# A change to a kernel

A Trainium2 kernel in Tile. Each change is traced through the code before it is run; then its result is given, and at the end why.

## The inputs

From the reference program:

~~~python
D_MODEL = 2048
BATCH = 1
SEQ = 256
DEPTH = 2
CTX_LEN = 256
GRID_W = 64
N_MIXERS = 3
RMS_EPS = 1e-6
F32 = jnp.float32
DN_DK = 128
DN_DV = 128
DN_HK = D_MODEL // 128
DN_HV = 2 * DN_HK
DN_QK = DN_HK * DN_DK
DN_VW = DN_HV * DN_DV
DN_CONV_CH = 2 * DN_QK + DN_VW
DN_CONV_K = 5
DN_CHUNK = 64
DN_PROJ = DN_CONV_CH + DN_VW + 4 * DN_HV
DA_DK = 128
DA_H = D_MODEL // (2 * DA_DK)
DA_QK = 2 * DA_H * DA_DK
DA_VW = DA_H * 2 * DA_DK
DA_PROJ = 2 * DA_QK + 2 * DA_VW
DA_BLOCK = 128
ROPE_THETA = 10000.0
NA_DH = 128
NA_H = D_MODEL // NA_DH
NA_W = NA_H * NA_DH
NA_PROJ = 4 * NA_W
NA_WR = 8
NA_WC = 16
kernel_name = 'hybrid_dit_deltanet_diffattn_natten'
_drawn_inputs = setup_inputs
def setup_inputs(seed: int = 0) -> dict:
    key = jax.random.key(seed)
    ks = iter(jax.random.split(key, 32))
    nrm = lambda shape, scale: jax.random.normal(next(ks), shape, F32) * scale
    n_dn = len(range(0, DEPTH, N_MIXERS))
    n_da = len(range(1, DEPTH, N_MIXERS))
    n_na = len(range(2, DEPTH, N_MIXERS))
    x = nrm((BATCH, SEQ, D_MODEL), 1.0)
    c = nrm((BATCH, D_MODEL), 1.0)
    ctx = nrm((BATCH, CTX_LEN, D_MODEL), 1.0)
    c_ctx = nrm((D_MODEL,), 1.0)
    norm_w = 1.0 + nrm((DEPTH, D_MODEL), 0.02)
    ada_w = nrm((DEPTH, D_MODEL, 3 * D_MODEL), D_MODEL ** -0.5)
    ada_b = nrm((DEPTH, 3 * D_MODEL), 0.02)
    dn_w_in = nrm((n_dn, D_MODEL, DN_PROJ), D_MODEL ** -0.5)
    dn_conv_w = nrm((n_dn, DN_CONV_CH, DN_CONV_K), DN_CONV_K ** -0.5)
    dn_a_log = jnp.log(jax.random.uniform(next(ks), (n_dn, 2, DN_HV), F32, 1.0, 16.0))
    dt = jnp.exp(jax.random.uniform(next(ks), (n_dn, 2, DN_HV), F32, math.log(1e-3), math.log(1e-1)))
    dn_dt_bias = dt + jnp.log(-jnp.expm1(-dt))
    dn_onorm_w = 1.0 + nrm((n_dn, DN_DV), 0.02)
    dn_w_out = nrm((n_dn, DN_VW, D_MODEL), DN_VW ** -0.5)
    da_w_in = nrm((n_da, D_MODEL, DA_PROJ), D_MODEL ** -0.5)
    da_lambda = nrm((n_da, 4, DA_DK), 0.1)
    da_subln_w = 1.0 + nrm((n_da, 2 * DA_DK), 0.02)
    da_w_out = nrm((n_da, DA_VW, D_MODEL), DA_VW ** -0.5)
    na_w_in = nrm((n_na, D_MODEL, NA_PROJ), D_MODEL ** -0.5)
    na_rpb = nrm((n_na, NA_H, 2 * NA_WR - 1, 2 * NA_WC - 1), 0.1)
    na_w_out = nrm((n_na, NA_W, D_MODEL), NA_W ** -0.5)
    final_norm_w = 1.0 + nrm((D_MODEL,), 0.02)
    return {'x': x, 'c': c, 'ctx': ctx, 'c_ctx': c_ctx,
            'norm_w': norm_w, 'ada_w': ada_w, 'ada_b': ada_b,
            'dn_w_in': dn_w_in, 'dn_conv_w': dn_conv_w, 'dn_a_log': dn_a_log, 'dn_dt_bias': dn_dt_bias,
            'dn_onorm_w': dn_onorm_w, 'dn_w_out': dn_w_out,
            'da_w_in': da_w_in, 'da_lambda': da_lambda, 'da_subln_w': da_subln_w, 'da_w_out': da_w_out,
            'na_w_in': na_w_in, 'na_rpb': na_rpb, 'na_w_out': na_w_out,
            'final_norm_w': final_norm_w}
def setup_inputs(seed=0):
    import zlib
    import numpy as np
    out = dict(_drawn_inputs(seed))
    spreads = {}
    factors = {'norm_w': 3.875,
     'dn_onorm_w': 5.545,
     'da_lambda': 7.695,
     'da_subln_w': 8.0,
     'final_norm_w': 2.876}
    for name, (base, spread) in spreads.items():
        noise = np.random.default_rng([zlib.crc32(name.encode()), seed]).standard_normal(out[name].shape)
        drawn = base * np.exp(spread * noise) if base else spread * noise
        out[name] = __import__('jax').numpy.asarray(drawn.astype(out[name].dtype))
    for name, factor in factors.items():
        out[name] = (out[name] * factor).astype(out[name].dtype)
    return out
~~~

## The kernel

This version passes the check below. Parts that the changes do not touch are left out, as marked.

~~~python
import math
from contextlib import ExitStack
import numpy as np
import concourse.bass as bass
import concourse.tile as tile
from concourse import mybir
from concourse._compat import with_exitstack
F32 = mybir.dt.float32
F32R = mybir.dt.float32r
F16 = mybir.dt.float16
BF16 = mybir.dt.bfloat16
AF = mybir.ActivationFunctionType
ALU = mybir.AluOpType
AX = mybir.AxisListType
PSUM = bass.MemoryType.PSUM
DRAM = bass.MemoryType.DRAM
P = 128
T = 512
NCH = 4
US = 129 * P
EPS = 1e-6
LAM_INIT = 0.8 - 0.6 * math.exp(-0.3)
ORDER = ((0, 1, 2, 3), (1, 0, 3, 2))
C_ID, C_ONE, C_TRI, C_GA, C_MAIN = 0, 128, 256, 512, 1024
# ... lines 25 to 49 left out
def body(ctx, tc, D, d, out):
    nc = tc.nc
    KT = D // P
    G = KT
    HV = 2 * KT
    NB = 4 * HV
    DAH = KT // 2
    NU = 2 * HV
    def pool(name, bufs=1, space=None, side=None, **kw):
        if space is not None:
            kw["space"] = space
        if side is not None:
            kw["side"] = side
        return tc.tile_pool(name=name, bufs=bufs, **kw)
# ... lines 64 to 66 left out
    def mm(o, l, r, start=True, stop=True):
        nc.tensor.matmul(o, l, r, start=start, stop=stop)
    cs = cst.tile([P, C_MAIN], F32, name="cs")
# ... lines 70 to 73 left out
    mhalf = cst.tile([P, 8], F32, name="mhalf")
    nc.vector.memset(mhalf, -0.5)
    def rsqrt_small(o, i, n, mul, eps, tag="rs_t"):
        tmp = cst.tile([P, 8], F32, name=tag, tag=tag, bufs=2)
        nc.vector.tensor_scalar(tmp[:, :n], i, mul, eps, ALU.mult, ALU.add)
        nc.gpsimd.tensor_tensor(o, tmp[:, :n], mhalf[:, :n], ALU.pow)
    def load_small(name, shape, src, pl=None):
        t = (pl or cst).tile(shape, F32, name=name)
        nc.sync.dma_start(t, src)
        return t
# ... lines 84 to 86 left out
    ab1 = cst.tile([P, 2, KT], F32, name="ab1")
    nc.vector.tensor_scalar(ab1, ab[:, :, KT:2 * KT], 1.0, None, ALU.add)
    abw = cst.tile([P, 2, KT], F32, name="abw")
    nc.vector.tensor_tensor(abw, ab1, nw, ALU.mult)
    shv = [cst.tile([P, KT, 2], F32, name=f"shv{l}") for l in range(2)]
    scv = [cst.tile([P, KT, 2], F32, name=f"scv{l}") for l in range(2)]
    gtv = [cst.tile([P, KT, 2], F32, name=f"gtv{l}") for l in range(2)]
    def raw_tile(src, nm):
        r = wp.tile([P, 512], F32, tag="raw", name=nm, bufs=4)
        n = src.shape[1]
        nc.sync.dma_start(r[:, :n], src)
        return r
    def ada_put(l, ct, ps, act=False):
        kind, k = divmod(ct, KT)
        o = (shv, scv, gtv)[kind][l][:, k, :]
        if act:
            sc, bi = (nw[:, l, k:k + 1], abw[:, l, k:k + 1]) if kind == 1 else (1.0, ab[:, l, ct:ct + 1])
            nc.scalar.activation(o, ps, AF.Identity, scale=sc, bias=bi)
        elif kind == 1:
            nc.vector.tensor_scalar(o, ps, ab1[:, l, k:k + 1], nw[:, l, k:k + 1], ALU.add, ALU.mult)
        else:
            nc.vector.tensor_scalar(o, ps, ab[:, l, ct:ct + 1], None, ALU.add)
    def ada_part(l, ct, q, cr, acc, NK):
        r = wp.tile([P, NK], F32, tag="ra", name=f"aw{l}_{ct}_{q}", bufs=2)
        nc.scalar.dma_start(r, d["adaw"][l, ct, :, q * NK:(q + 1) * NK])
        for s in range(2):
            pr = wp.tile([P, NK], F32, tag="rp", name=f"rp{l}_{ct}_{q}{s}", bufs=1)
            nc.gpsimd.tensor_tensor(pr, r, cr[:, s], ALU.mult)
            nc.scalar.activation(pr, pr, AF.Copy, accum_out=acc[:, s, q:q + 1])
    def ada_fin(l, ct, acc):
        m = cst.tile([P, 2], F32, name=f"am{l}_{ct}", tag="am", bufs=2)
        nc.vector.tensor_reduce(m, acc, AX.X, ALU.add)
        ada_put(l, ct, m)
    def ada_late(lcs):
        for _ in ada_pieces(lcs):
            pass
    def ada_pieces(lcs):
        NK = 256
        NQ = D // NK
        accs = {lc: cst.tile([P, 2, NQ], F32, name=f"al{lc[0]}_{lc[1]}", tag="al", bufs=5) for lc in lcs}
        for q in range(NQ):
            yield
            cr = wp.tile([P, 2, NK], F32, name=f"cr{lcs[0]}{q}", tag="cr", bufs=2)
            for s in range(2):
                nc.scalar.dma_start(cr[:, s], sc_d[s:s + 1, q * NK:(q + 1) * NK].to_broadcast([P, NK]))
            for lc in lcs:
                ada_part(*lc, q, cr, accs[lc], NK)
        for lc in lcs:
            ada_fin(*lc, accs[lc])
    def ada_load(l, pr, pl, tag, bufs):
        W = 8 * P
        for q in range(2 * D // W):
            r = pl.tile([P, W], F32, tag=tag, name=f"ar{l}_{pr}{q}", bufs=bufs)
            o = q * W % D
            nc.sync.dma_start(r, d["adaw"][l, 2 * pr + q * W // D, :, o:o + W])
            for k in range(W // 256):
                yield r[:, k * 256:(k + 1) * 256]
    def ada_pair(l, pr, rs, ps, pl):
        for kt, r in enumerate(rs):
            j = 32 * (kt % 4)
            mm(ps[j:j + 32, :256], sc2[:, kt, :], r, kt < 4, kt >= KT - 4)
        row = pl.tile([P, 256], F32, tag="arow", name=f"arow{l}_{pr}", bufs=1)
        nc.scalar.copy(row, ps[:, :256])
        for hf in range(2):
            mm(ps[:, 256 + 2 * hf:258 + 2 * hf], row[:, hf * P:(hf + 1) * P], sel4)
        for hf in range(2):
            ada_put(l, 2 * pr + hf, ps[:, 256 + 2 * hf:258 + 2 * hf], True)
    def split(hi, lo, src, lo_eng="pool"):
        nc.scalar.copy(hi, src)
        e = nc.gpsimd if lo_eng == "pool" else nc.vector
        e.tensor_tensor(lo, src, hi.bitcast(F32), ALU.subtract)
    dve_lo = [False]
    step_ = [256]
    def w_pieces(src, nm):
        n = src.shape[1]
        sub = 512
        ss = step_[0]
        for q in range(n // sub):
            r = raw_tile(src[:, q * sub:(q + 1) * sub], f"{nm}r{q}")
            for e in range(0, sub, ss):
                hi, lo = (wp.tile([P, ss], F32R, tag=f"w{x}", name=f"{nm}{x}{q}{e}", bufs=3) for x in ("hi", "lo"))
                split(hi, lo, r[:, e:e + ss], "dve" if dve_lo[0] and q % 2 == 0 else "pool")
                yield q * sub + e, ss, hi, lo
    def rstd_rows(acc, ntok, ptile, dg):
        nt = ntok // P
        ps = ptile()
        for i in range(nt):
            mm(ps[:, i:i + 1], acc[:, i * P:(i + 1) * P], ones[:, 0:1])
        rt = cst.tile([P, 4], F32, name="rr_t", bufs=2)
        rsqrt_small(rt[:, :nt], ps[:, :nt], nt, 1.0 / D, EPS)
        nc.vector.tensor_tensor(dg[:, :nt], ident.unsqueeze(1).to_broadcast([P, nt, P]),
                                rt[:, :nt].unsqueeze(2).to_broadcast([P, nt, P]), ALU.mult)
        ps2 = ptile()
        mm(ps2[:, :ntok], ones, dg[:, :nt].rearrange("p a b -> p (a b)"))
        return ps2[:, :ntok]
    def make_h(x, kt, rrow, l, hhi, hlo, tmp, eng):
        t = tmp.tile([P, T], F32, tag="mh", name=f"mh{l}_{kt}", bufs=2)
        for s, xs in enumerate(x):
            sl = slice(s * 256, (s + 1) * 256)
            eng.tensor_tensor(t[:, sl], xs, rrow[:, sl], ALU.mult)
            nc.scalar.activation(t[:, sl], t[:, sl], AF.Identity,
                                 bias=shv[l][:, kt, s:s + 1], scale=scv[l][:, kt, s:s + 1])
        nc.scalar.copy(hhi[:, kt, :], t)
        nc.vector.tensor_tensor(hlo(kt), t, hhi[:, kt, :].bitcast(F32), ALU.subtract)
    yd = dram.tile([HV, P, T], F32, name="yd")
    xs_d = dram.tile([KT, P, T], F32, name="xs_d")
    sc_d = dram.tile([2, D], F32, name="sc_d")
    mb_d = [dram.tile([8, US], F16, name=f"mb_d{i}") for i in range(2)]
    tu_d = [[dram.tile([8, US], F16, name=f"tu_d{i}{j}") for j in range(2)] for i in range(2)]
    gc_d = dram.tile([NCH, NU, P], F32, name="gc_d")
    hp = pool("hp", reuse_waits="tile")
    hpool = hp.__enter__()
    hhi = hpool.tile([P, KT, T], F32R, name="hhi")
    hlo = {}
    def hl(kt):
        if kt not in hlo:
            hlo[kt] = hpool.tile([P, T], F32R, tag="hlo", name=f"hlo{kt}", bufs=KT)
        return hlo[kt]
    psm_cm = pool("psm", space=PSUM, reuse_waits="tile")
    psm = psm_cm.__enter__()
    def pt_(tag, bufs):
        return psm.tile([P, T], F32, tag=tag, name=tag, bufs=bufs)
    pj = lambda: pt_("pj", 2)
    tr = lambda: pt_("tr", 1)
    iv = lambda: pt_("iv", 2)
    gq = lambda: pt_("gq", 1)
    def sb():
        return psm.tile([P, 2, 2, P], F32, tag="sb", name="sb", bufs=1)
    def so():
        return psm.tile([P, 2, 2, P], F32, tag="so", name="so", bufs=1)
    gp_cm = pool("gp", side="right")
    gp = gp_cm.__enter__()
    gct, eg, kd, egl, lnb = (gp.tile([P, NCH, 2, HV], F32, name=n) for n in ("gct", "eg", "kd", "egl", "lnb"))
    zt = gp.tile([P, P], F16, name="zt")
    nc.vector.memset(zt, 0.0)
    t0_cm = pool("t0", reuse_waits="tile")
    t0 = t0_cm.__enter__()
    HKT = KT // 2
    sc2 = t0.tile([P, KT, 32], F32, name="sc2")
    nc.vector.memset(sc2, 0.0)
    cth = t0.tile([P, KT, 2], F32, name="cth")
    nc.scalar.activation(cth, cT, AF.Tanh, scale=0.5)
    nc.vector.scalar_tensor_tensor(cth, cth, 1.0, cT, ALU.add, ALU.mult)
    nc.vector.tensor_scalar(sc2[:, :, 0:2], cth, 0.5, None, ALU.mult)
    sel4 = t0.tile([P, 2], F32, name="sel4")
    nc.vector.tensor_reduce(sel4, ident.rearrange("p (j s) -> p s j", s=32)[:, :2, :], AX.X, ALU.add)
    W2 = 2 * D // P
    rc = gp.tile([P, W2], F32, name="rc")
    nc.sync.dma_start(rc, d["crow"].rearrange("s (p i) -> (s p) i", i=W2))
    rth = t0.tile([P, W2], F32, name="rth")
    nc.scalar.activation(rth, rc, AF.Tanh, scale=0.5)
    nc.vector.scalar_tensor_tensor(rc, rth, 1.0, rc, ALU.add, ALU.mult)
    nc.vector.tensor_scalar(rc, rc, 0.5, None, ALU.mult)
    ta_cm = pool("ta", reuse_waits="tile")
    EARLY = [("ba", d["wba"], so()), ("k0", d["win"][0, 1], pj()), ("q0", d["win"][0, 0], pj())]
    if NB < P:
        EARLY = EARLY[1:]
    early = {n: (ps if len(ps.shape) == 2 else ps.rearrange("p a b i -> p (a b i)")) for n, _, ps in EARLY}
    hh = lambda kt: hhi[:, kt, :]
    SK = 2
    acc0 = t0.tile([P, T], F32, name="acc0")
    rrow0 = t0.tile([P, T], F32, name="rrow0")
    xt = [hpool.tile([P, T], F32, tag="hlo", name=f"xt{kt}", bufs=KT) for kt in range(KT)]
    ta = ta_cm.__enter__()
    with tc.high_priority():
        for kt in range(KT):
            nc.sync.dma_start(xt[kt], d["xT"][:, kt])
        nc.scalar.activation(acc0, xt[0], AF.Square)
        for kt in range(1, KT):
            sq = ta.tile([P, T], F32, tag="mh", name=f"sq{kt}", bufs=2)
            nc.scalar.activation(sq, xt[kt], AF.Square)
            nc.vector.tensor_tensor(acc0, acc0, sq, ALU.add)
        nc.scalar.copy(rrow0, rstd_rows(acc0, T, iv, ta.tile([P, 4, P], F32, name="rr_dg0")))
        np_ = 0
        for k0 in range(0, KT, SK):
            for kind in range(2):
                pr = kind * HKT + k0 // 2
                ada_pair(0, pr, ada_load(0, pr, ta, "ar", 8), (gq, tr)[np_ % 2](), ta)
                np_ += 1
            for kt in range(k0, k0 + 2):
                make_h((xt[kt][:, 0:256], xt[kt][:, 256:512]), kt, rrow0, 0, hhi, hl, ta, nc.gpsimd)
            for n, src, _ in EARLY:
                w = SK * P
                r = ta.tile([P, w], F32, tag="er", name=f"e{n}r{k0}", bufs=6)
                nc.sync.dma_start(r, src[:, k0 * P:k0 * P + w])
                hi = ta.tile([P, w], F32R, tag="eh", name=f"e{n}h{k0}", bufs=6)
                lo = ta.tile([P, w], F32R, tag="el", name=f"e{n}l{k0}", bufs=6)
                split(hi, lo, r)
                for k in range(SK):
# ... lines 276 to 280 left out
        ta_cm.__exit__(None, None, None)
        convw = load_small("convw", [P, 4 * KT, 5], d["convw"], gp)
        adt = load_small("adt", [P, 2, 2, HV],
                         d["adt"].to_broadcast([P, NB]).rearrange("p (k d h) -> p k d h", k=2, d=2), gp)
    t0_cm.__exit__(None, None, None)
    lv = cst.tile([P, 3, P], F32, name="lv")
    nc.sync.dma_start(lv, d["consts"][:, C_LV + 4 * P:C_LV + 7 * P].rearrange("p (l i) -> p l i", l=3))
    e16 = cst.tile([P, 16, 16], F32, name="e16")
# ... lines 289 to 293 left out
    onw_h = cst.tile([P, 1], F32, name="onw_h")
    nc.vector.tensor_scalar(onw_h, onw, 0.5, None, ALU.mult)
    sw_h = cst.tile([P, 2], F32, name="sw_h")
# ... lines 297 to 312 left out
    def gates(ps):
        sh = [P, NCH, 2, HV]
        HOME = dict(t1="at0", bt="at0", e1="at1", u1="at1", w1="at2", t0="at2", e0="O0", u0="O0", w0="O1", g="O1",
                    raw="x", be="x", beta="y", kt="y", baT="S", r0="kx", r1="ma", ea="gt_ea", z="at0")
        homes = {}
        def tl(name, shape):
            h = HOME[name]
            tag, bufs = h.rstrip("012"), {"a": 3, "O": 2}.get(h[0], 1)
            if len(shape) != 4 or shape[1] != NCH:
                return dl.tile(shape, F32, name="gt_" + name, tag=tag, bufs=bufs)
            if h not in homes:
                homes[h] = [dl.tile([P, 2] + sh[1:], F32, name="gt_" + h, tag=tag, bufs=bufs), 0]
            t, k = homes[h]
            homes[h][1] += 1
            return t[:, k]
        if ps is None:
# ... lines 329 to 332 left out
            bh = dl.tile([P, KT, P], F32R, name="bh", tag="th", bufs=2)
            bl = dl.tile([P, KT, P], F32R, name="bl", tag="th", bufs=2)
            split(bh, bl, z)
            ps = so().rearrange("p a b i -> p (a b i)")
            for kt in range(KT):
                mm(ps, bh[:, kt, :], hh(kt), kt == 0, False)
                mm(ps, bh[:, kt, :], hl(kt), False, False)
                mm(ps, bl[:, kt, :], hh(kt), False, kt == KT - 1)
        baT = tl("baT", [P, T])
        nc.vector.tensor_copy(baT, ps)
        pt = gq()
        for c in range(NCH):
            nc.tensor.transpose(pt[:, c * P:(c + 1) * P], baT[:, c * P:(c + 1) * P], ident)
        ba = pt.rearrange("p (c x) -> p c x", c=NCH)[:, :, :NB].rearrange("p c (d k h) -> p c d k h", d=2, k=2)
        n = NCH * 2 * HV
        fl = lambda a: a.rearrange("p c d h -> p (c d h)")
        wide = lambda a: a.unsqueeze(1).to_broadcast(sh)
        t2 = [tl(f"t{k}", sh) for k in range(2)]
        bt = tl("bt", sh)
        nc.vector.tensor_tensor(t2[1], ba[:, :, :, 1, :], wide(adt[:, 1]), ALU.add)
        nc.vector.tensor_copy(bt, ba[:, :, :, 0, :])
        ea = tl("ea", [P, 2, HV])
        nc.scalar.activation(ea, adt[:, 0], AF.Exp)
        nc.vector.tensor_scalar(ea, ea, -1.0, None, ALU.mult)
        def softplus(k):
            t, e, u, w = t2[k], tl(f"e{k}", sh), tl(f"u{k}", sh), tl(f"w{k}", sh)
            nc.scalar.activation(e, t, AF.Abs)
            nc.scalar.activation(e, e, AF.Exp, scale=-1.0)
            nc.vector.tensor_scalar(u, e, 2.0, None, ALU.add)
            nc.vector.reciprocal(w, u)
            nc.vector.tensor_tensor(u, e, w, ALU.mult)
            nc.vector.tensor_tensor(e, u, u, ALU.mult)
            nc.vector.tensor_scalar(w, e, 2.0 / 17.0, None, ALU.mult)
            for m in (15, 13, 11, 9, 7, 5, 3):
                nc.vector.scalar_tensor_tensor(fl(w), fl(w), 2.0 / m, fl(e), ALU.add, ALU.mult)
            nc.vector.scalar_tensor_tensor(fl(w), fl(w), 2.0, fl(u), ALU.add, ALU.mult)
            nc.vector.scalar_tensor_tensor(fl(w), fl(t), 0.0, fl(w), ALU.max, ALU.add)
            return w
        w = softplus(1)
        g = tl("g", sh)
        nc.vector.tensor_tensor(g, w, wide(ea), ALU.mult)
        tri = lambda dd: cs[:, C_TRI + dd * P:C_TRI + (dd + 1) * P]
        for a in range(2):
            p3 = (gq, tr)[a]()
            for c in range(2):
                for dd in range(2):
                    q = 2 * c + dd
                    mm(p3[:HV, q * P:(q + 1) * P], g[:, 2 * a + c, dd, :], tri(dd))
            r = tl(f"r{a}", [HV, 4, P])
            nc.scalar.copy(r.rearrange("p q i -> p (q i)"), p3[:HV])
            nc.sync.dma_start(gc_d[2 * a:2 * a + 2].rearrange("c (d h) i -> h (c d) i", d=2), r)
        p1 = so().rearrange("p a b i -> p (a b i)")
        p1v = p1[:, :n].rearrange("p (c d h) -> p c d h", c=NCH, d=2)
        for dd in range(2):
            for c in range(NCH):
                mm(p1v[:, c, dd, :], tri(dd), g[:, c, dd, :])
        mm(p1[:, n:2 * n], ones, fl(g))
        nc.vector.tensor_scalar(t2[0], bt, -1.0, None, ALU.mult)
        nc.vector.tensor_scalar(lnb, softplus(0), -1.0, None, ALU.mult)
        tc.keep_in_program_order(nc.scalar.activation(eg, p1v, AF.Exp))
        tc.keep_in_program_order(nc.scalar.dma_start(sc_d.rearrange("s (p i) -> (s p) i", i=W2), rc))
        nc.scalar.activation(egl, p1[:, n:2 * n].rearrange("p (c d h) -> p c d h", c=NCH, d=2), AF.Exp)
        raw = tl("raw", sh)
        nc.vector.tensor_copy(raw, p1v)
        nc.vector.tensor_tensor(gct, raw, lnb, ALU.subtract)
        e = tl("be", sh)
        nc.scalar.activation(e, bt, AF.Exp, scale=-1.0)
        nc.vector.tensor_scalar(e, e, 1.0, None, ALU.add)
        beta = tl("beta", sh)
        nc.vector.reciprocal(beta, e)
        t = tl("kt", sh)
        nc.vector.tensor_tensor(fl(t), p1[:, n:2 * n], fl(raw), ALU.subtract)
        nc.scalar.activation(t, t, AF.Exp)
        nc.vector.tensor_tensor(kd, t, beta, ALU.mult)
    gates(early.get("ba"))
    full = lambda a: a.rearrange("u (j i) -> j u i", i=P)[:P]
    diag = lambda a: bass.AP(tensor=a[:].tensor, offset=a[:].offset, ap=[[16 * P + 16, 64], [P, 16], [1, 16]])
    for i in range(2):
        for j in range(2):
            nc.sync.dma_start(full(tu_d[i][j]), zt.unsqueeze(1).to_broadcast([P, 8, P]))
    def conv_silu(ps, ci, nm):
        y = dl.tile([P, 2, 256], F32, tag="cy", name=f"cy{nm}", bufs=1)
        pv = ps.rearrange("p (s t) -> p s t", s=2)
        w = lambda k: convw[:, ci, k:k + 1]
        nc.scalar.activation(y, pv, AF.Copy, scale=w(2))
        for k in (0, 1, 3, 4):
            o = k - 2
            ys = slice(max(0, -o), 256 - max(0, o))
            xs = slice(max(0, o), 256 - max(0, -o))
            nc.vector.scalar_tensor_tensor(y[:, :, ys], pv[:, :, xs], w(k), y[:, :, ys], ALU.mult, ALU.add)
        yf = y.rearrange("p s t -> p (s t)")
        th = dl.tile([P, T], F32, tag="th", name=f"th{nm}", bufs=2)
        nc.scalar.activation(th, yf, AF.Tanh, scale=0.5)
        return yf, th
    def silu2(o, th, y):
        nc.vector.scalar_tensor_tensor(o, th, 1.0, y, ALU.add, ALU.mult)
    class Event:
        def __init__(self):
            self.at = None
    class Res:
        def __init__(self, n):
            self.free = n
    evs = {}
    def ev(*k):
        return evs.setdefault(k, Event())
    res = {k: Res(n) for k, n in dict(pj=2, th=2, kT=3, qT=3, v=3, sz0=2,
                                      sz1=2, gq=1, m=4, uf=8, at=3).items()}
    class Drive:
        def __init__(self):
            self.now = 0.0
            self.live = []
        def add(self, prio, gen, lat=0.0):
            self.live.append([prio, self.now + lat, gen, None])
        def set(self, *k, lat=0.0):
            ev(*k).at = self.now + lat
        def ok(self, x):
            w = x[3]
            if isinstance(w, Event):
                return w.at is not None and w.at <= self.now
            if isinstance(w, tuple):
                return res[w[0]].free >= w[1]
            return x[1] <= self.now
        def step(self, x):
            if isinstance(x[3], tuple):
                res[x[3][0]].free -= x[3][1]
            x[3] = None
            r = next(x[2], None)
            if r is None:
                self.live.remove(x)
            elif isinstance(r, Event) or isinstance(r[0], str):
                x[3] = r
            else:
                self.now += r[0]
                x[1] = self.now + r[1]
        def run(self):
            while self.live:
                rd = [x for x in self.live if self.ok(x)]
                if rd:
                    self.step(min(rd, key=lambda x: x[0]))
                    continue
                ts = [x[1] for x in self.live if x[3] is None]
                ts += [x[3].at for x in self.live if isinstance(x[3], Event) and x[3].at is not None]
                ts = [t for t in ts if t > self.now]
                assert ts, [(x[0], x[3]) for x in self.live]
                self.now = min(ts)
    dr = Drive()
    LX = 1.8
    def free(k, n=1, lat=0.0):
        if lat:
            dr.add(0, later(k, n), lat)
        else:
            res[k].free += n
    def later(k, n):
        res[k].free += n
        return
        yield
    def post_k(g, ps):
# ... lines 490 to 497 left out
        kT = dl.tile([P, NCH, P], F32, tag="kT", name=f"kT{g}", bufs=3)
        kt_ = dl.tile([P, NCH, P], F32, tag="ktok", name=f"ktok{g}", bufs=3)
        pt = tr()
        for c in range(NCH):
            nc.tensor.transpose(pt[:, c * P:(c + 1) * P], th[:, c * P:(c + 1) * P], ident)
        free("th")
        ssk = dl.tile([P, 4], F32, tag="ssk", name=f"ssk{g}", bufs=2)
        jk = dl.tile([P, P], F32, tag="jk", name=f"jk{g}", bufs=1)
        for c in range(NCH):
            nc.scalar.activation(jk, pt[:, c * P:(c + 1) * P], AF.Square, accum_out=ssk[:, c:c + 1])
        rk = dl.tile([P, 4], F32, tag="rk", name=f"rk{g}", bufs=2)
        rsqrt_small(rk, ssk, 4, 1.0, 4e-6)
        for c in range(NCH):
            nc.scalar.activation(kt_[:, c], pt[:, c * P:(c + 1) * P], AF.Copy, scale=rk[:, c:c + 1])
        yield 0.87, 6.0 * LX
        pt2 = tr()
        for c in range(NCH):
            nc.tensor.transpose(pt2[:, c * P:(c + 1) * P], kt_[:, c], ident)
        nc.vector.tensor_copy(kT, pt2.rearrange("p (c i) -> p c i", c=NCH))
        sts[g].update(kT=kT, ktok=kt_)
        yield 0.87, 1.5 * LX
        dr.set("kT", g)
    def post_q(g, ps):
# ... lines 521 to 523 left out
        qT = dl.tile([P, NCH, P], F32, tag="qT", name=f"qT{g}", bufs=3)
        rq = dl.tile([P, 4], F32, tag="rq", name=f"rq{g}", bufs=3)
# ... lines 526 to 534 left out
        pq = tr()
        for c in range(NCH):
            mm(pq[:, c:c + 1], q2[:, c * P:(c + 1) * P], ones[:, 0:1])
        free("th")
# ... lines 539 to 542 left out
    def post_z(g, h, ps):
        yield (f"sz{h}", 1)
        yield ("th", 1)
        z = dl.tile([P, T], F32, tag=f"sz{h}", name=f"sz{g}{h}", bufs=2)
        th = dl.tile([P, T], F32, tag="th", name=f"zth{g}{h}", bufs=2)
        nc.scalar.activation(th, ps, AF.Tanh, scale=0.5)
        silu2(z, th, ps)
        free("th")
        free("pj")
        sts[g].setdefault("sz", {})[h] = z
        dr.set("sz", g, h)
    def post_v(g, h, ps):
        if h == 0:
            yield ("v", 2)
            sts[g]["v"] = [dl.tile([P, 2, 2, P], F32, tag="v", name=f"v{g}{i}", bufs=3) for i in range(2)]
            dr.set("vt", g)
        else:
            yield ev("vt", g)
        yield ("th", 1)
        y, th = conv_silu(ps, 2 * KT + 2 * g + h, f"g{g}v{h}")
        silu2(th, th, y)
        free("pj")
        dr.set("conv", g, f"v{h}")
        yield 0.0, 8.0 * LX
        v = sts[g]["v"]
        pv = tr()
        for c in range(NCH):
            nc.tensor.transpose(pv[:, c * P:(c + 1) * P], th[:, c * P:(c + 1) * P], ident)
        free("th")
        pvv = pv.rearrange("p (c i) -> p c i", c=NCH)
        for i in range(2):
            nc.scalar.activation(v[i][:, :, h, :], pvv[:, 2 * i:2 * i + 2], AF.Copy, scale=0.5)
        yield 0.87, 2.0 * LX
        dr.set("v", g, h)
    def filler():
        seq = [("k", 0), ("q", 0), ("v0", 0), ("v1", 0), ("k", 1)]
        for g in range(G):
            seq += [("z0", g), ("z1", g), ("q", g + 1), ("v0", g + 1), ("v1", g + 1), ("k", g + 2)]
        for kind, g in seq:
            if g >= G:
                continue
            slot = dict(q=0, k=1, v0=2, v1=3, z0=4, z1=5)[kind]
            nm = f"g{g}{kind}"
            key = f"{kind[0]}{g}{kind[1:]}"
            if key in early:
                ps = early[key]
                res["pj"].free -= 1
            else:
                yield ("pj", 1)
                ps = pj()
                for off, step, hi, lo in w_pieces(d["win"][g, slot], nm):
                    for k in range(step // P):
                        kt = off // P + k
                        ks = slice(k * P, (k + 1) * P)
                        mm(ps, hi[:, ks], hh(kt), kt == 0, False)
                        mm(ps, hi[:, ks], hl(kt), False, False)
                        mm(ps, lo[:, ks], hh(kt), False, kt == KT - 1)
                        yield 0.65, 0.0
            post = dict(k=post_k, q=post_q).get(kind)
            dr.add(4, post(g, ps) if post else (post_z if kind[0] == "z" else post_v)(g, int(kind[1]), ps), 0.2)
    def quad(t):
        return t.rearrange("p (u i) -> p u i", u=4)
    def decay(g, c, s, tag):
        gr = dl.tile([P, 4, P], F32, tag=tag, name=f"{tag}{g}{c}", bufs=1)
        gsrc = gc_d[c].rearrange("(d h) i -> d h i", d=2)
        for dd in range(2):
            nc.sync.dma_start(gr[:, 2 * dd:2 * dd + 2, :],
                              gsrc[dd:dd + 1, 2 * g:2 * g + 2, :].rearrange("d h i -> d (h i)").to_broadcast([P, 2 * P])
                              .rearrange("p (h i) -> p h i", h=2))
        for u in range(4):
            dd, h = divmod(u, 2)
            j = 2 * g + h
            nc.vector.tensor_scalar(gr[:, u], gr[:, u], gct[:, c, dd, j:j + 1], lnb[:, c, dd, j:j + 1],
                                    ALU.subtract, ALU.min)
        nc.scalar.activation(gr, gr, AF.Exp)
        return gr
    def scaled(o, gr, pg, s, nm):
        gm = dl.tile([P, 2, P], F32, tag="gm", name=f"gm{s}{nm}", bufs=1)
        nc.vector.tensor_tensor(gm, pg.unsqueeze(1).to_broadcast([P, 2, P]), gam[:, s], ALU.mult)
        nc.vector.tensor_tensor(o.rearrange("p (d h) i -> p d h i", d=2), gr.rearrange("p (d h) i -> p d h i", d=2),
                                gm.unsqueeze(2).to_broadcast([P, 2, 2, P]), ALU.mult)
    def block_inv(g, half, m16):
        par = half
        nm = f"{g}{half}"
        nc.scalar.dma_start(full(mb_d[par]), m16.rearrange("p d c h i -> p (d c h) i"))
        bk = dl.tile([64, 16, 16], F16, tag="bk", name=f"bk{nm}", bufs=1)
        nc.sync.dma_start(bk, diag(mb_d[par]))
        X = dl.tile([64, 16, 16], F32, tag="bX", name=f"bX{nm}", bufs=1)
        Y = dl.tile([64, 16, 16], F32, tag="bY", name=f"bY{nm}", bufs=1)
        pr = dl.tile([64, 16, 16], F32, tag="bP", name=f"bP{nm}", bufs=1)
        TU = dl.tile([64, 2, 16, 16], F16, tag="bT", name=f"bT{nm}", bufs=1)
        nc.vector.tensor_scalar(X[:32], bk[:32].rearrange("p j i -> p i j"), -1.0, None, ALU.mult)
        nc.vector.tensor_scalar(X[32:], bk[32:], -1.0, None, ALU.mult)
        nc.scalar.copy(Y, e16[:64])
        for i in range(1, 16):
            nc.vector.tensor_tensor(pr[:, :i, :i], X[:, i, :i].unsqueeze(1).to_broadcast([64, i, i]),
                                    Y[:, :i, :i].rearrange("p j c -> p c j"), ALU.mult)
            nc.vector.tensor_reduce(Y[:, i, :i], pr[:, :i, :i], AX.X, ALU.add)
        for dd in range(2):
            ps_ = slice(32 * dd, 32 * dd + 32)
            nc.scalar.copy(TU[ps_, dd], Y[ps_])
            nc.scalar.copy(TU[ps_, 1 - dd], Y[ps_].rearrange("p j i -> p i j"))
        for j in range(2):
            nc.scalar.dma_start(diag(tu_d[par][j]), TU[:, j])
        return [tu_d[par][j].rearrange("(d c h) (j i) -> c j d h i", d=2, c=2, i=P) for j in range(2)]
    def stream_m():
        for g in range(G):
            yield ev("kT", g)
            kT = sts[g]["kT"]
            for half in range(2):
                yield ("m", 1)
                yield ("gq", 1)
                if g > 0:
                    for p in range(2):
                        yield ev("ld", g - 1, half, p)
                nm = f"{g}{half}"
                m16 = dl.tile([P, 2, 2, 2, P], F16, tag="m16", name=f"m16{nm}", bufs=4)
                ml = dl.tile([P, 2, 2, 2, P], BF16, tag="ml", name=f"ml{nm}", bufs=4)
                pg = gq()
                for k in range(2):
                    c = 2 * half + k
                    mm(pg[:, k * P:(k + 1) * P], kT[:, c], kT[:, c])
                for k in range(2):
                    c = 2 * half + k
                    gr = decay(g, c, 0, "grm")
                    ma = dl.tile([P, 4, P], F32, tag="ma", name=f"ma{g}{c}", bufs=1)
                    scaled(ma, gr, pg[:, k * P:(k + 1) * P], 0, f"{g}{c}")
                    nc.gpsimd.tensor_tensor(ma, ma, ident.unsqueeze(1).to_broadcast([P, 4, P]), ALU.add)
                    mv = ma.rearrange("p (d h) i -> p d h i", d=2)
                    nc.scalar.copy(m16[:, :, k], mv)
                    nc.gpsimd.tensor_tensor(ml[:, :, k], mv, m16[:, :, k], ALU.subtract)
                sts[g].setdefault("m", []).append((m16, ml))
                sts[g].setdefault("tu", []).append(block_inv(g, half, m16))
                dr.set("tu", g, half, lat=46)
                free("gq", 1, 14)
                yield 0.44, 12.0 * LX
    def stream_lev(p):
        for g in range(G):
            for half in range(2):
# ... lines 682 to 687 left out
                def t16(tag):
                    return dl.tile([P, 4, P], F16, tag=f"{tag}{p}", name=f"{tag}{g}{c}", bufs=1)
                lvb = lambda n: lv[:, n - 4].unsqueeze(1).to_broadcast([P, 4, P])
                Tm, U = t16("T"), t16("U")
                for dst, src in ((Tm, tu[0]), (U, tu[1])):
# ... lines 693 to 696 left out
                for n in range(4, 7):
# ... lines 698 to 701 left out
                    R = t16("R")
# ... lines 703 to 707 left out
                    if last:
                        uf = dl.tile([P, 4, P], F16, tag="uf", name=f"uf{g}{c}", bufs=8)
# ... lines 710 to 722 left out
    def stream_at():
        for g in range(G):
# ... lines 725 to 730 left out
            for half in range(2):
# ... lines 732 to 737 left out
                for k in range(2):
                    c = 2 * half + k
                    gr = decay(g, c, 1, "gra")
                    at = dl.tile([P, 4, P], F32, tag="at", name=f"at{g}{c}", bufs=3)
                    scaled(at, gr, pg[:, k * P:(k + 1) * P], 1, f"{g}{c}")
                    st["at"][c] = at
                dr.set("at", g, half, lat=8.0 * LX)
                free("gq", 1, 14)
                yield 0.44, 8.0 * LX
    def stream_b():
        if "k1" in early:
            yield ev("conv", 1, "k")
        for g in range(G):
# ... lines 751 to 753 left out
            S = dl.tile([P, 2, 2, P], F32, tag="S", name=f"S{g}", bufs=1)
            for half in range(2):
                for k in range(2):
                    yield ev("uf", g, 2 * half + k)
                O = dl.tile([P, 2, 2, P], F32, tag="O", name=f"O{g}{half}", bufs=2)
# ... lines 759 to 767 left out
    def steps_b(g, t, half, st, S, O):
# ... lines 769 to 775 left out
        DH = [(dd, h) for dd in range(2) for h in range(2)]
        def vec(tag, dt=F32):
            return dl.tile([P, 2, 2, P], dt, tag=tag, name=f"{tag}{g}{t}", bufs=1)
        if t < 3:
            kx = vec("kx")
            for dd in range(2):
                nc.gpsimd.tensor_tensor(kx[:, dd], ktok[:, cd[dd]].unsqueeze(1).to_broadcast([P, 2, P]),
                                        kd[:, cd[dd], dd, 2 * g:2 * g + 2].unsqueeze(2).to_broadcast([P, 2, P]),
                                        ALU.mult)
        if t > 0:
# ... lines 786 to 789 left out
            for dd, h in DH:
                nc.vector.scalar_tensor_tensor(y[:, dd, h], b[:, dd, h], col(eg, dd, h), v[:, cd[dd] % 2, h],
                                               ALU.mult, ALU.subtract)
        else:
            y = v
        yb = vec("yb", BF16)
        nc.scalar.copy(fl(yb), fl(y))
        if t > 0:
# ... lines 798 to 800 left out
            for dd, h in DH:
                c = cd[dd] % 2
                if t == 2:
                    nc.scalar.activation(O[:, c, h], o1[:, c, h], AF.Copy, scale=col(eg, dd, h))
                else:
                    nc.vector.scalar_tensor_tensor(O[:, c, h], o1[:, c, h], col(eg, dd, h), O[:, c, h],
                                                   ALU.mult, ALU.add)
            yield 1.7, 2.6 * LX
# ... lines 809 to 811 left out
        for dd, h in DH:
# ... lines 813 to 817 left out
        for dd, h in DH:
            mm(b[:, dd, h], m16[:, dd, cd[dd] % 2, h], x0[:, dd, h], True, False)
            mm(b[:, dd, h], ml[:, dd, cd[dd] % 2, h], x0[:, dd, h], False, True)
        rb = vec("yb", BF16)
        nc.vector.tensor_tensor(fl(rb), fl(y), fl(b), ALU.subtract)
        yield 0.43, 1.8 * LX
        b = sb()
        for dd, h in DH:
# ... lines 826 to 829 left out
        if t < 3:
# ... lines 831 to 835 left out
            else:
                for dd, h in DH:
                    nc.vector.scalar_tensor_tensor(S[:, dd, h], S[:, dd, h], col(egl, dd, h), b[:, dd, h],
                                                   ALU.mult, ALU.subtract)
        if t % 2 == 0:
            yield ev("at", g, half)
        at = st["at"]
        o0 = so()
        for dd, h in DH:
# ... lines 845 to 847 left out
        else:
            nc.vector.tensor_tensor(fl(O), fl(O), fl(o0), ALU.subtract)
        yield (1.74 if t < 3 else 0.87), (2.2 if 0 < t < 3 else 1.0) * LX
    def chain_fin(g, half, O):
# ... lines 852 to 857 left out
        ss = dl.tile([P, 2, 2], F32, tag="ss", name=f"ss{g}{c0}", bufs=2)
        jk = dl.tile([P, P], F32, tag="jk", name=f"jko{g}{c0}", bufs=1)
        for c in range(2):
            for h in range(2):
                nc.scalar.activation(jk, O[:, c, h], AF.Square, scale=rq[:, c0 + c:c0 + c + 1],
                                     accum_out=ss[:, c, h:h + 1])
        f = dl.tile([P, 2, 2], F32, tag="f", name=f"f{g}{c0}", bufs=2)
        rsqrt_small(f.rearrange("p a b -> p (a b)"), ss.rearrange("p a b -> p (a b)"), 4, 1.0 / P, EPS, "rs_f")
        nc.vector.tensor_tensor(f, f, rq[:, c0:c0 + 2].unsqueeze(2).to_broadcast([P, 2, 2]), ALU.mult)
        for c in range(2):
            for h in range(2):
                nc.scalar.activation(O[:, c, h], O[:, c, h], AF.Copy, scale=f[:, c, h:h + 1])
        yield 0.0, 18
        pt = so()
# ... lines 872 to 883 left out
    def stream_ada(lcs, dt):
        for i in range(0, len(lcs), 4):
            for _ in ada_pieces(lcs[i:i + 4]):
                yield 0.0, dt
    NM_ = 24 * KT // 16
# ... lines 889 to 891 left out
    def spread(lcs, i, n, b):
        bs = [lcs[k:k + b] for k in range(0, len(lcs), b)]
        for k, x in enumerate(bs):
            if k * n // len(bs) == i:
                ada_late(x)
# ... lines 897 to 906 left out
    HH = HV // 2
    ya_cm = pool("ya")
    ya = ya_cm.__enter__()
    class Heads:
        def __init__(self, lo):
            self.lo, self.got = lo, {}
        def __getitem__(self, i):
            if i not in self.got:
                rs = raw_tile(yd[self.lo + i], f"yr{self.lo + i}")
                hi, l = (ya.tile([P, T], F32R, tag=f"y{x}{i}", name=f"y{x}{self.lo + i}") for x in "hl")
                split(hi, l, rs, "dve")
                self.got[i] = hi, l
            return self.got[i]
    def wout_tile(ps, src, nm, ys, n, first, last):
        cnt = 0
        tot = src.shape[1] // P
        for off, step, hi, lo in w_pieces(src, nm):
            for k in range(step // P):
                yh, yl = ys[off // P + k]
                ks = slice(k * P, (k + 1) * P)
                st_, sp_ = first and cnt == 0, last and cnt == tot - 1
                mm(ps[:, :n], hi[:, ks], yh, st_, False)
                mm(ps[:, :n], hi[:, ks], yl, False, False)
                mm(ps[:, :n], lo[:, ks], yh, False, sp_)
                cnt += 1
# ... lines 932 to 934 left out
    for ct in range(KT):
        ps = pj()
        wout_tile(ps, d["wout"][0, ct], f"woA{ct}", yA, T, True, True)
        x = dl.tile([P, T], F32, tag="th", name=f"xb{ct}", bufs=2)
# ... lines 939 to 948 left out
    xl = xlp.tile([P, KT, 256], F32, name="xl")
    xc_cm = pool("xcp", side="right")
    xcp = xc_cm.__enter__()
    xc = xcp.tile([P, KT, 256], F32, name="xc")
    acc1 = xcp.tile([P, T], F32, name="acc1")
    yB = Heads(HH)
    for ct in range(KT):
# ... lines 956 to 959 left out
        for s, xx in enumerate((xc, xl)):
# ... lines 961 to 964 left out
            else:
                sq = xcp.tile([P, 256], F32, tag="sq1", name=f"sq{ct}{s}", bufs=2)
# ... lines 967 to 973 left out
    hhi2 = h2.tile([P, KT, T], F32R, name="hhi2")
    hlo2 = h2.tile([P, KT, T], F32R, name="hlo2")
    hal = lambda kt: hlo2[:, kt, :]
    rrow1 = xcp.tile([P, T], F32, name="rrow1")
    nc.scalar.copy(rrow1, rstd_rows(acc1, T, tr, xcp.tile([P, 4, P], F32, name="rr_dg1")))
# ... lines 979 to 986 left out
    def pl(tag, bufs):
        return psl.tile([P, T], F32, tag=tag, name=tag, bufs=bufs)
    plm = pl("sm", 1)
    lp = cst.tile([P, 2], F32, name="lp")
# ... lines 991 to 993 left out
    le = cst.tile([P, 2], F32, name="le")
    nc.scalar.activation(le, plm[:, :2], AF.Exp)
    nlam = cst.tile([P, 1], F32, name="nlam")
    nc.vector.tensor_tensor(nlam, le[:, 1:2], le[:, 0:1], ALU.subtract)
    nc.vector.tensor_scalar(nlam, nlam, LAM_INIT, None, ALU.subtract)
    yh2 = l1.tile([P, KT, 256], F32R, name="yh2")
    yl2 = l1.tile([P, KT, 256], F32R, name="yl2")
    cl = l1.tile([P, C_E16 - C_COS], F32, name="cl")
# ... lines 1002 to 1007 left out
    NP_ = KT // 4
    def rope(ps, sl, nm):
        o = l1.tile([P, 256], F32, tag="ro", name=f"ro{nm}", bufs=2)
        tt = l1.tile([P, 256], F32, tag="rt", name=f"rt{nm}", bufs=2)
        for q in range(4):
            a, b = slice(32 * q, 32 * q + 32), slice(32 * (q ^ 1), 32 * (q ^ 1) + 32)
            nc.vector.tensor_tensor(tt[a], ps[b, sl], sinT[b], ALU.mult)
        nc.vector.tensor_tensor(o, ps[:, sl], cosT, ALU.mult)
        nc.vector.tensor_tensor(o, o, tt, ALU.add)
        return o
    def mm3(o, a, b, start=True, stop=True):
        mm(o, a[0], b[0], start, False)
        mm(o, a[0], b[1], False, False)
        mm(o, a[1], b[0], False, stop)
    def pair(shape, tag, nm, bufs):
        return [l1.tile(shape, F32R, tag=tag + x, name=nm + x, bufs=bufs) for x in "hl"]
    for p in range(NP_):
# ... lines 1025 to 1036 left out
        for hd in range(2):
# ... lines 1038 to 1040 left out
            sg = l1.tile([P, 2, 256], F32, tag="sg", name=f"sg{dh}", bufs=2)
# ... lines 1042 to 1051 left out
            for j in range(2):
                ps = project(d["daw"][2, 2 * dh + j], f"dg{dh}{j}", hlh, hll, 256, pl("pj", 4))
                th = l1.tile([P, 256], F32, tag="lth", name=f"lth{dh}{j}", bufs=2)
                nc.scalar.activation(th, ps[:, :256], AF.Tanh, scale=0.5)
                nc.vector.scalar_tensor_tensor(sg[:, j], th, 1.0, ps[:, :256], ALU.add, ALU.mult)
            on = []
            for qt in range(2):
                es = l1.tile([P, 2], F32, tag="es", name=f"es{dh}{qt}", bufs=2)
                pe = []
                for j in range(2):
                    pS = pl("at", 3)
                    mm3(pS, [x[:, qt * P:(qt + 1) * P] for x in qT[j]], kT[j])
                    mx = l1.tile([P, 1], F32, tag="mx", name=f"mx{dh}{qt}{j}", bufs=2)
                    nc.vector.tensor_reduce(mx, pS, AX.X, ALU.max)
                    nc.vector.tensor_scalar(mx, mx, -(P ** -0.5), None, ALU.mult)
                    e = l1.tile([P, T], F32, tag="pe", name=f"pe{dh}{qt}{j}", bufs=3)
                    nc.scalar.activation(e, pS, AF.Exp, bias=mx, scale=P ** -0.5, accum_out=es[:, j:j + 1])
                    pe.append(e)
                rc = l1.tile([P, 2], F32, tag="rc", name=f"rc{dh}{qt}", bufs=2)
                nc.vector.reciprocal(rc, es)
                nc.vector.tensor_tensor(rc[:, 1:2], rc[:, 1:2], nlam, ALU.mult)
                nc.scalar.activation(pe[1], pe[1], AF.Copy, scale=rc[:, 1:2])
                nc.vector.scalar_tensor_tensor(pe[0], pe[0], rc[:, 0:1], pe[1], ALU.mult, ALU.add)
                pT = pl("at", 3)
# ... lines 1076 to 1083 left out
                jk = l1.tile([P, 256], F32, tag="ljk", name=f"ljk{dh}{qt}", bufs=1)
                ss = l1.tile([P, 1], F32, tag="lss", name=f"lss{dh}{qt}", bufs=2)
                nc.scalar.activation(jk, po[:, :256], AF.Square, accum_out=ss)
                f = l1.tile([P, 1], F32, tag="lf", name=f"lf{dh}{qt}", bufs=2)
                rsqrt_small(f, ss, 1, 1.0 / 256, 1e-5)
                o = l1.tile([P, 256], F32, tag="lo", name=f"lo{dh}{qt}", bufs=2)
                nc.scalar.activation(o, po[:, :256], AF.Copy, scale=f)
                on.append(o)
            pT = pl("at", 3).rearrange("p (j q i) -> p j q i", j=2, q=2)
# ... lines 1093 to 1095 left out
            for j in range(2):
                y = l1.tile([P, 256], F32, tag="ly", name=f"ly{dh}{j}", bufs=2)
# ... lines 1098 to 1101 left out
    accf = l1.tile([P, 256], F32, name="accf")
    for ct in range(KT):
# ... lines 1104 to 1108 left out
        else:
            sq = l1.tile([P, 256], F32, tag="lth", name=f"sqf{ct}", bufs=2)
# ... lines 1111 to 1113 left out
    rrf = l1.tile([P, 256], F32, name="rrf")
    nc.scalar.copy(rrf, rstd_rows(accf, 256, lambda: pl("sm", 1),
                                  l1.tile([P, 4, P], F32, tag="pe", name="rr_dg2", bufs=3)))
    OQ = max(1, KT // 8)
    for i, q in enumerate(range(0, KT, OQ)):
        eng = nc.gpsimd if i % 3 == 1 else nc.vector
        xo = xl[:, q:q + OQ]
        eng.tensor_tensor(xo, xo, rrf.unsqueeze(1).to_broadcast([P, OQ, 256]), ALU.mult)
        nc.sync.dma_start(out[:, q:q + OQ, :], xo)
    psl_cm.__exit__(None, None, None)
# ... lines 1124 to 1126 left out
def layout(inp):
    c_ = np.ascontiguousarray
    x = inp["x"][0]
    D = x.shape[1]
    KT = D // P
    HV = 2 * KT
# ... lines 1133 to 1143 left out
    a["lam"] = c_(inp["da_lambda"][0].T)
    a["adt"] = c_(np.stack([inp["dn_a_log"][0], inp["dn_dt_bias"][0]], 0).reshape(1, 4 * HV))
    def wtiles(w):
        k, n = w.shape
        return c_(w.reshape(k // P, P, n // P, P).transpose(2, 1, 0, 3).reshape(n // P, P, k))
# ... lines 1149 to 1157 left out
    a["win"] = win
    a["wba"] = c_(wi[:, 6 * D:].reshape(KT, P, 4 * HV).transpose(1, 0, 2).reshape(P, KT * 4 * HV))
    wo = inp["dn_w_out"][0]
    a["wout"] = np.stack([wtiles(wo[:D]), wtiles(wo[D:])], 0)
# ... lines 1162 to 1168 left out
def build(nc, arrays, D):
    d = {n: nc.dram_tensor(f"in_{n}_dram", a.shape, mybir.dt.from_np(a.dtype), kind="ExternalInput").ap()
         for n, a in arrays.items()}
    out = nc.dram_tensor("out_0_dram", (P, D // P, 256), F32, kind="ExternalOutput").ap()
    with tile.TileContext(nc, schedule_with_timeline_sim=True) as tc:
        body(tc, D, d, out)
def kernel(**inputs):
    import concourse.bacc as bacc
    from concourse.bass_utils import run_bass_kernel_spmd
    inp = {k: np.asarray(v) for k, v in inputs.items()}
    arrays, D = layout(inp)
    nc = bacc.Bacc("TRN2", target_bir_lowering=False, num_devices=1)
    build(nc, arrays, D)
    r = run_bass_kernel_spmd(nc, [{f"in_{n}_dram": a for n, a in arrays.items()}], core_ids=[0])
    o = r.results[0]["out_0_dram"]
    return np.ascontiguousarray(o.transpose(1, 0, 2).reshape(D, 256).T)[None]
~~~

## The check

Each version is built for the chip and then run in the instruction-level simulator with its race detector on. The run must end, and the outputs must be finite and agree with the reference within bounds. A version can fail by a data race, a semaphore race, a deadlock, NaN or inf, wrong values, a read of memory that it has not written, or a refusal by the build. The simulator fills memory that was never written with NaN and refuses most reads of bytes that still belong to an earlier tile. Tile gives a tile its slot at its first write; tiles of one tag take their slots in the order in which the code first writes them, while other ready work may be reordered; a deadlock over slots is found when the kernel is built. The race detector takes semaphore waits and drains, with what follows from them, as order. Queue order serves between TensorE's matmuls and transposes, except in the row-tile case below; on another engine it does not order a compute instruction's write after an earlier compute instruction's read, whatever the distance. It also counts as data races, when nothing orders them, two engines on one PSUM bank and 32-partition quadrant, reads included; two matmuls from different row tiles of one tiling mode into one bank and quadrant; and two Pool instructions in which different Q7 cores both read or both write the same 16 partitions, the cores being counted from each operand's start partition. A wait on an engine's compute instruction covers its earlier compute instructions. Most reads of SBUF or PSUM bytes last written under another tensor's name are refused, padding included.

## Change 1, to the kernel above

~~~diff
--- before.py
+++ after.py
@@ -216,7 +216,7 @@
         return psm.tile([P, 2, 2, P], F32, tag="so", name="so", bufs=1)
     gp_cm = pool("gp", side="right")
     gp = gp_cm.__enter__()
-    gct, eg, kd, egl, lnb = (gp.tile([P, NCH, 2, HV], F32, name=n) for n in ("gct", "eg", "kd", "egl", "lnb"))
+    gct, eg, kd, egl = (gp.tile([P, NCH, 2, HV], F32, name=n) for n in ("gct", "eg", "kd", "egl"))
     zt = gp.tile([P, P], F16, name="zt")
     nc.vector.memset(zt, 0.0)
     t0_cm = pool("t0", reuse_waits="tile")
@@ -388,13 +388,13 @@
                 mm(p1v[:, c, dd, :], tri(dd), g[:, c, dd, :])
         mm(p1[:, n:2 * n], ones, fl(g))
         nc.vector.tensor_scalar(t2[0], bt, -1.0, None, ALU.mult)
-        nc.vector.tensor_scalar(lnb, softplus(0), -1.0, None, ALU.mult)
+        nlnb = softplus(0)
         tc.keep_in_program_order(nc.scalar.activation(eg, p1v, AF.Exp))
         tc.keep_in_program_order(nc.scalar.dma_start(sc_d.rearrange("s (p i) -> (s p) i", i=W2), rc))
         nc.scalar.activation(egl, p1[:, n:2 * n].rearrange("p (c d h) -> p c d h", c=NCH, d=2), AF.Exp)
         raw = tl("raw", sh)
         nc.vector.tensor_copy(raw, p1v)
-        nc.vector.tensor_tensor(gct, raw, lnb, ALU.subtract)
+        nc.vector.tensor_tensor(gct, raw, nlnb, ALU.add)
         e = tl("be", sh)
         nc.scalar.activation(e, bt, AF.Exp, scale=-1.0)
         nc.vector.tensor_scalar(e, e, 1.0, None, ALU.add)
@@ -612,9 +612,8 @@
         for u in range(4):
             dd, h = divmod(u, 2)
             j = 2 * g + h
-            nc.vector.tensor_scalar(gr[:, u], gr[:, u], gct[:, c, dd, j:j + 1], lnb[:, c, dd, j:j + 1],
-                                    ALU.subtract, ALU.min)
-        nc.scalar.activation(gr, gr, AF.Exp)
+            nc.scalar.activation(gr[:, u], gr[:, u], AF.Relu, scale=-1.0, bias=gct[:, c, dd, j:j + 1])
+        nc.scalar.activation(gr, gr, AF.Exp, scale=-1.0)
         return gr
     def scaled(o, gr, pg, s, nm):
         gm = dl.tile([P, 2, P], F32, tag="gm", name=f"gm{s}{nm}", bufs=1)
~~~

### Trace

**Step 1. The diff, hunk by hunk.**
- Hunk 1 (pool `gp`): `lnb` is dropped; `gct, eg, kd, egl` stay as [128, 4, 2, 32] fp32. With HV = 32 that is 1024 bytes per partition fewer.
- Hunk 2 (`gates`): the negation into `lnb` goes and `nlnb = softplus(0)` keeps the returned view. `gct` becomes `raw + nlnb`.
- Hunk 3 (`decay`, tags `grm` and `gra`): four VectorE subtract/min instructions become four ScalarE `Relu` with `scale=-1.0` and a [128,1] bias from `gct`. The `Exp` gains `scale=-1.0`.

**Step 2. Which bytes does `nlnb` name, and do they survive until the later read?**
`softplus(0)` returns `w`, from `tl("w0", sh)`, and `HOME` gives w0 = "O1". The other user of "O1" is `g`. `tl` makes one tile with a leading 2 and hands out `t[:, k]` in call order.

`g = tl("g", sh)` comes first and takes index 0. `softplus(0)` comes later and takes index 1. `softplus(1)` used `w1`, which lives in "at2", so it does not touch "O1". No third name maps to "O1", so index 1 is never rewritten inside `gates`.

After the call come `raw` and `be` (tile "x"), then `beta` and `kt` (tile "y"). None lies in tag `O`. The next tiles of tag `O` come from `stream_b`. Tile releases a slot only after all accessors, and the `gct` add is now one of them. The region is intact at the read.

**Step 3. Is the sign of `gct` right?**
`t2[0]` is `-bt`, so `w` = softplus(-b) = -ln(beta). Before, `lnb = -w` and `gct = raw - lnb = raw + w`. Now it is `raw + nlnb` = raw + w. The value is identical. Shapes are both [128, 4, 2, 32], both inputs are in SBUF from partition 0, and fp32 `ALU.add` is ordinary on VectorE.

**Step 4. Does `decay` still compute the same number?**
Write r for the row value and c for `raw` on the partition, L = ln(beta) ≤ 0.
- Before: exp(min(r - c + L, L)) = beta·exp(min(r - c, 0)).
- After: Relu gives max(c - L - r, 0), then exp of its negative gives exp(min(r - c + L, 0)).

For r ≤ c, r - c + L ≤ 0 and both agree. Trial: r = -5, c = -2, L = -0.7. Before: min(-3.7, -0.7) = -3.7. After: -max(3.7, 0) = -3.7. On the diagonal r = c gives L in both; the row and the column sums come from different matmuls, so a rounding excess no longer clamps exactly to L, but that is rounding size.

For r > c they differ: r = -2, c = -5, L = -0.7 gives -0.7 before and 0 after. Does that reach an output? `g` is w times `ea`, and `ea` is -exp(...), so `g` ≤ 0 and cumulative sums fall along each direction. r > c is therefore the anti-causal side. `scaled` multiplies by `gm = pg * gam`. The fill of `gam` is in a left-out line, so its zeros are not visible; a clamp that yields just beta there has meaning only for entries that `gam` zeroes. Both forms are at most 1 there, so a zero mask removes either without NaN.

**Step 5. Can `Relu` or `Exp` overflow or be refused?**
The argument to `Exp` is never above 0, so it ends between 0 and 1. The Trainium skill's ScalarE page gives ACTIVATE as func(scale·in + bias), with bias as a [128,1] pointer, and lists relu in `exp_and_others`. The kernel already uses `bias=mx, scale=P ** -0.5`. `gct[:, c, dd, j:j + 1]` is [128,1]; for g = 0, u = 0: j = 0; u = 3: dd = 1, j = 1; for g = 15, u = 3: j = 31, inside 32.

**Step 6. Ordering on ScalarE.**
The two `nc.sync.dma_start` into `gr` are followed by four in-place `Relu` on `gr[:, 0..3]`, then one `Exp` over all of `gr`. The same-engine read after write is tracked by Tile on the tile `gr`, which emits the semaphore. `scaled` on VectorE waits on `Exp` as before. With `bufs=1`, the next `gr` DMA waits for the previous readers.

Can the work moved to ScalarE wait in a circle? The new instructions need only the `gr` loads and `gct`, both earlier; `gct` needs no stream tile. No cycle appears.

**Step 7. Removed name.**
All printed uses of `lnb` were the allocation, the two lines in `gates` and the one in `decay`; all are gone. `lvb` is another name. Left-out lines cannot be checked for it.

**Step 8. Weighing.**
The riskiest new access is the late read of `nlnb` in tile "O1", closed by `homes[h][1] += 1`, which gives `g` and `w0` separate halves. The value change is confined to entries that the mask should remove. The forecast is a pass; the remaining doubt is the unseen fill of `gam` and an unseen use of `lnb`.

Verdict before the run: it passes the check (chance of passing: 90 in 100).

### Result

The version passed the check.

## Why change 1 passed

A near version produced NaN or inf:

~~~text
NonfiniteError: dt.float32@grm00_1590_set:[[512, 128], [1, 128]]_acted has 5655 nonfinite elements, 34.515380859375%
~~~

From that version to this one:

~~~diff
--- before.py
+++ after.py
@@ -217,5 +217,5 @@
     gp_cm = pool("gp", side="right")
     gp = gp_cm.__enter__()
-    gct, eg, kd, egl, lnb = (gp.tile([P, NCH, 2, HV], F32, name=n) for n in ("gct", "eg", "kd", "egl", "lnb"))
+    gct, eg, kd, egl = (gp.tile([P, NCH, 2, HV], F32, name=n) for n in ("gct", "eg", "kd", "egl"))
     zt = gp.tile([P, P], F16, name="zt")
     nc.vector.memset(zt, 0.0)
@@ -389,5 +389,5 @@
         mm(p1[:, n:2 * n], ones, fl(g))
         nc.vector.tensor_scalar(t2[0], bt, -1.0, None, ALU.mult)
-        nc.vector.tensor_scalar(lnb, softplus(0), -1.0, None, ALU.mult)
+        nlnb = softplus(0)
         tc.keep_in_program_order(nc.scalar.activation(eg, p1v, AF.Exp))
         tc.keep_in_program_order(nc.scalar.dma_start(sc_d.rearrange("s (p i) -> (s p) i", i=W2), rc))
@@ -395,5 +395,5 @@
         raw = tl("raw", sh)
         nc.vector.tensor_copy(raw, p1v)
-        nc.vector.tensor_tensor(gct, lnb, raw, ALU.subtract)
+        nc.vector.tensor_tensor(gct, raw, nlnb, ALU.add)
         e = tl("be", sh)
         nc.scalar.activation(e, bt, AF.Exp, scale=-1.0)
@@ -613,12 +613,12 @@
             dd, h = divmod(u, 2)
             j = 2 * g + h
-            nc.scalar.activation(gr[:, u], gr[:, u], AF.Exp, bias=gct[:, c, dd, j:j + 1])
+            nc.scalar.activation(gr[:, u], gr[:, u], AF.Relu, scale=-1.0, bias=gct[:, c, dd, j:j + 1])
+        nc.scalar.activation(gr, gr, AF.Exp, scale=-1.0)
         return gr
     def scaled(o, gr, pg, s, nm):
         gm = dl.tile([P, 2, P], F32, tag="gm", name=f"gm{s}{nm}", bufs=1)
         nc.vector.tensor_tensor(gm, pg.unsqueeze(1).to_broadcast([P, 2, P]), gam[:, s], ALU.mult)
-        for dd in range(2):
-            nc.vector.scalar_tensor_tensor(o[:, 2 * dd:2 * dd + 2], gr[:, 2 * dd:2 * dd + 2], 1.0,
-                                           gm[:, dd].unsqueeze(1).to_broadcast([P, 2, P]), ALU.min, ALU.mult)
+        nc.vector.tensor_tensor(o.rearrange("p (d h) i -> p d h i", d=2), gr.rearrange("p (d h) i -> p d h i", d=2),
+                                gm.unsqueeze(2).to_broadcast([P, 2, 2, P]), ALU.mult)
     def block_inv(g, half, m16):
         par = half
~~~

The riskiest place is the argument of `Exp` in `decay`. With r the row value, c the `raw` value on the partition and L = ln(beta), r - c + L turns positive wherever r exceeds c by more than -L, which is the anti-causal side. fp32 `Exp` overflows for large arguments.

Here `AF.Relu, scale=-1.0, bias=gct[...]` forms max(c - L - r, 0), and `nc.scalar.activation(gr, gr, AF.Exp, scale=-1.0)` then sees an argument of at most 0, so the result lies between 0 and 1. The earlier kernel was protected by `ALU.subtract, ALU.min` against `lnb` before its `Exp`.

The near version stored `gct` as `lnb` minus `raw` and ran `AF.Exp, bias=gct[...]` unclamped; its `ALU.min` with 1.0 came afterwards, in `scaled`. The message names `grm00`, an `_acted` output of pattern [[512, 128], [1, 128]]: one `gr[:, u]` of 128 × 128 = 16384 values, 5655 of them nonfinite (34.5 %). Overflow to inf is the likely kind; the message does not say which.

The deciding rule, that a nonfinite value on the way fails, comes from the message and the check: a later clamp comes too late. What the near version's values would do on a chip was not run.

The trace in hindsight. The forecast was right. Step 5 decided it: "The argument to `Exp` is never above 0", which is the bound that the near version lacked; step 4 gives the same bound by algebra. Recounted: 4 × 2 × 32 × 4 = 1024 bytes; the trial gives -3.7 both ways; j ends at 31; `w0` and `g` are the only names on "O1". Step 4 rested on the unseen fill of `gam`, and step 7 on left-out lines for `lnb`; the pass settles both for this check, since the version built and its values agreed.

To carry over. When a clamp moves around an `Exp`, check that it still bounds the argument before the exponential, on the entries a mask later removes too, because the simulator rejects a nonfinite intermediate.
